# A change to a kernel

A Trainium2 kernel in Tile for eight cores. Each change is traced through the code before it is run; then its result is given, and at the end why.

## The inputs

From the reference program:

~~~python
D_MODEL = 1024
BATCH = 1
SEQ = 1024
DEPTH = 1
HEAD_DIM = 64
NSA_HEADS = 8
NSA_KV_HEADS = 2
SWA_HEADS = 8
SWA_KV_HEADS = 2
CMP_BLOCK = 32
CMP_STRIDE = 16
CMP_HIDDEN = 256
SLC_BLOCK = 64
N_SELECT = 16
NSA_WINDOW = 512
SWA_WINDOW = 128
Q_BLOCK = 128
RMS_EPS = 1e-6
NEG = -1e30
BIG = 1e30
NSA_WIDTH = NSA_HEADS * HEAD_DIM
SWA_WIDTH = SWA_HEADS * HEAD_DIM
KV_NSA = NSA_KV_HEADS * HEAD_DIM
KV_SWA = SWA_KV_HEADS * HEAD_DIM
SPLIT_SIZES = (NSA_WIDTH, 2 * KV_NSA, 2 * KV_NSA, 2 * KV_NSA, 3 * NSA_HEADS, NSA_WIDTH,
               SWA_WIDTH, 2 * KV_SWA, SWA_WIDTH, 2 * D_MODEL)
D_IN = sum(SPLIT_SIZES)
kernel_name = 'hybrid_nsa_swa_sink_gated_block'
_drawn_inputs = setup_float32
def setup_float32(seed: int = 0) -> dict:
    key = jax.random.key(0)
    ks = jax.random.split(key, 20)
    D, L, dh = D_MODEL, DEPTH, HEAD_DIM
    nrm = lambda k, shape, fan: jax.random.normal(k, shape, jnp.float32) * (fan ** -0.5)
    return {
        'x': jax.random.normal(ks[0], (BATCH, SEQ, D), jnp.float32),
        'c': jax.random.normal(ks[1], (BATCH, D), jnp.float32),
        'w_ada': nrm(ks[2], (L, D, 3 * D), D) * 0.5,
        'b_ada': 0.01 * jax.random.normal(ks[3], (L, 3 * D), jnp.float32),
        'g_pre': 1.0 + 0.05 * jax.random.normal(ks[4], (L, D), jnp.float32),
        'g_post': 1.0 + 0.05 * jax.random.normal(ks[5], (L, D), jnp.float32),
        'w_in': nrm(ks[6], (L, D, D_IN), D),
        'pe_cmp_k': 0.02 * jax.random.normal(ks[7], (L, CMP_BLOCK, dh), jnp.float32),
        'pe_cmp_v': 0.02 * jax.random.normal(ks[8], (L, CMP_BLOCK, dh), jnp.float32),
        'w_cmp_k1': nrm(ks[9], (L, CMP_BLOCK * dh, CMP_HIDDEN), CMP_BLOCK * dh),
        'w_cmp_k2': nrm(ks[10], (L, CMP_HIDDEN, dh), CMP_HIDDEN),
        'w_cmp_v1': nrm(ks[11], (L, CMP_BLOCK * dh, CMP_HIDDEN), CMP_BLOCK * dh),
        'w_cmp_v2': nrm(ks[12], (L, CMP_HIDDEN, dh), CMP_HIDDEN),
        'w_o_nsa': nrm(ks[13], (L, NSA_WIDTH, D), NSA_WIDTH),
        'w_o_swa': nrm(ks[14], (L, SWA_WIDTH, D), SWA_WIDTH),
        'w_out': nrm(ks[15], (L, D, D), D),
        'sinks': jax.random.normal(ks[16], (L, SWA_HEADS), jnp.float32),
    }
def setup_float32(seed=0):
    import zlib
    import numpy as np
    out = dict(_drawn_inputs(seed))
    spreads = {}
    factors = {'b_ada': 4.259, 'pe_cmp_k': 64.0, 'pe_cmp_v': 8.0}
    for name, (base, spread) in spreads.items():
        noise = np.random.default_rng([zlib.crc32(name.encode()), seed]).standard_normal(out[name].shape)
        drawn = base * np.exp(spread * noise) if base else spread * noise
        out[name] = __import__('jax').numpy.asarray(drawn.astype(out[name].dtype))
    for name, factor in factors.items():
        out[name] = (out[name] * factor).astype(out[name].dtype)
    return out
def setup_inputs():
    return {k: jnp.asarray(v).astype(jnp.bfloat16) for k, v in setup_float32(0).items()}
~~~

## The kernel

This version passes the check below. Parts that the changes do not touch are left out, as marked.

~~~python
import functools
import ml_dtypes
import numpy as np
import concourse.bass as bass
from concourse import mybir
from concourse.kernels.custom_comms.operand import DstId
from concourse.libnrt import get_dma_mask_from_physical, logical_to_physical_core_id
BF = mybir.dt.bfloat16
F32 = mybir.dt.float32
ACT = mybir.ActivationFunctionType
ALU = mybir.AluOpType
AX = mybir.AxisListType
N = 8
S = 1024
D = 1024
P = 128
# ... lines 17 to 19 left out
EPS = 1e-6
KA = 100
SINK = 64
# ... lines 23 to 29 left out
def _const_tables():
    i = np.arange(P)
    ident = np.eye(P)
# ... lines 33 to 45 left out
def _aug_tables():
# ... lines 47 to 49 left out
    for h in range(8):
        sl = 2.0 ** (-(h + 1))
# ... lines 52 to 71 left out
def _chip(arm):
    r = arm.logical % N
    base = arm.logical - r
    return r, [_phys(arm.node_id_4, base + t) for t in range(N)], int(arm) % 128
def _masks(me, cores, per):
    order = sorted(range(len(cores)), key=lambda t: bin(get_dma_mask_from_physical(me, cores[t])).count("1"))
    taken, out = 0, [0] * len(cores)
    for t in order:
        free = get_dma_mask_from_physical(me, cores[t]) & ~taken
        mine = [e for e in range(16) if free >> e & 1][:per]
        assert len(mine) == per
        out[t] = sum(1 << e for e in mine)
        taken |= out[t]
    return out
def kernel(tc, ins, outs):
    nc = tc.nc
    out = outs[0]
    w_in = ins["w_in"]
# ... lines 90 to 93 left out
    ET = mybir.EngineType
    with tc.sbuf_pool(name="sb", bufs=1) as sb, tc.sbuf_pool(name="wk", bufs=2) as wk, tc.psum_pool(
        name="ps", bufs=6
    ) as psA, tc.psum_pool(name="pso", bufs=2) as psO:
        def T(name, shape, dt=BF):
            return sb.tile(shape, dt, name=name)
        def bank():
            return psA.tile([P, 512], F32, name="bank", tag="bank")
        def tileO():
            return psO.tile([P, 512], F32, name="op", tag="op")
        xn_mine = T("xn_mine", [P, 4, 8, P])
# ... lines 105 to 107 left out
        gate_mine = T("gate_mine", [P, 1], F32)
        gate_all = T("gate_all", [P, 8, 1], F32)
        kraw = T("kraw", [P, S])
        ka = {b: T("ka_" + b, [P, S]) for b in ("s", "w", "b")}
        va = {b: T("va_" + b, [P, 8, 65]) for b in ("s", "w", "b")}
        gi_mine = T("gi_mine", [P, 8, 4], F32)
# ... lines 114 to 130 stand in the diff
            def transfer(arm, phys, mask, sem, pieces):
                to = DstId(rid=arm.pa.rid, pnc=phys % N)
                return bass.RemoteDMATransfer(
                    dma_engine_mask=mask,
                    pieces=[
                        ([src], [bass.Dst(dst, rid=to.rid, pnc=to.pnc, write_sem=sem.sem)]) for src, dst in pieces
                    ],
                )
            def exchange(build, local=None):
                for arm in tc.SwitchCoreId([ET.Pool], n=512):
                    r, cores, me = _chip(arm)
                    tr = build(arm, r, cores, me)
                    if tr:
                        cc.remote_dma_fused(tr, local_sem=local)
            x_h = T("x_h", [P, 4, D])
            xv = ins["x"][0].rearrange("(t p) d -> p t d", p=P)
# ... lines 147 to 150 left out
            nc.vector.memset(epsd[:, 0:1], EPS * D)
            nc.vector.memset(epsd[:, 1:2], EPS)
            warm = T("warm", [P, 1], F32)
            c1 = T("c1", list(c1_np.shape))
            w_ada = T("w_ada", [P, 8, 384])
            wav = ins["w_ada"][0].rearrange("(k p) c -> p k c", p=P)
            nc.sync.dma_start(out=x_h[:, 0:1, :], in_=xv[:, 0:1, :])
            nc.scalar.dma_start(out=c1[:, 0:384], in_=c1_d[:, 0:384])
            nc.scalar.dma_start(out=cT[:], in_=ins["c"][0].rearrange("(k p) -> p k", p=P))
            nc.scalar.activation(out=warm[:], in_=epsd[:, 0:1], func=ACT.Sqrt)
            nc.sync.dma_start(out=x_h[:, 1:2, :], in_=xv[:, 1:2, :])
            nc.sync.dma_start(out=x_h[:, 2:4, :], in_=xv[:, 2:4, :])
            pid = nc.sync.partition_id()
            nc.sync.dma_start(out=w_ada[:, :, 0:256], in_=wav[:, :, bass.ds(pid * 256, 256)])
            nc.sync.dma_start(out=bT[:, 0:2], in_=ins["b_ada"][0, bass.ds(pid * 256, 256)].rearrange("(j p) -> p j", p=P))
            ident = c1[:, 0:128]
# ... lines 167 to 185 left out
            kc = T("kc", [P, P])
# ... lines 187 to 197 left out
            def norm(i):
                xt = x_h[:, i, :]
                ss = wk.tile([P, 1], F32, name="ss", bufs=4)
                if i % 2 == 0:
                    junk = wk.tile([P, D], BF, name="junk", bufs=1)
# ... lines 203 to 213 left out
                for h in range(2):
                    tp = bank()
                    for k in range(4):
                        kk = 4 * h + k
                        nc.tensor.matmul(tp[:, k * P : (k + 1) * P], lhsT=x_h[:, i, kk * P : (kk + 1) * P], rhs=dg[:], start=True, stop=True)
                    dst = xn_mine[:, i, 4 * h : 4 * h + 4, :].rearrange("p k r -> p (k r)")
# ... lines 220 to 223 left out
                def send_xn(arm, r, cores, me):
                    pair = [cores[r], cores[r ^ 1]]
                    m = _masks(me, pair, 8)
                    src = xn_mine[:, i].rearrange("p k s -> p (k s)")
                    dst = xn_all[:, (r % 2) * 4 + i].rearrange("p k s -> p (k s)")
# ... lines 229 to 233 left out
            for _ in range(10):
# ... lines 235 to 237 left out
            mps = bank()
# ... lines 239 to 243 left out
            nc.vector.tensor_tensor(out=mod_mine[:], in0=mps[:, 0:2], in1=bT[:, 0:2], op=ALU.add)
            def send_mod(arm, r, cores, me):
                m = _masks(me, cores, 2)
                return [transfer(arm, cores[t], m[t], e1, [(mod_mine[:], mod_all[:, r, :])]) for t in range(N)]
            exchange(send_mod, loc)
            norm(2)
            norm(3)
            idle = bank()
            for _ in range(5):
                nc.tensor.matmul(idle[:], lhsT=ident, rhs=x_h[:, 0, 0:512], start=True, stop=True)
            nc.scalar.activation(out=warm[:], in_=xn_mine[:, 3, 7, 0:1], func=ACT.Tanh)
            nc.vector.tensor_copy(out=w_sb[:, 0, 128:130], in_=xn_mine[:, 3, 3, 126:128])
            nc.scalar.copy(out=w_sb[:, 0, 130:132], in_=xn_mine[:, 3, 7, 126:128])
            wload(128, 64, pid * 64)
            wload(192, 64, pid * 64 + 1816)
# ... lines 259 to 261 left out
            nc.sync.dma_start(out=pe[:, 0:64], in_=ins["pe_cmp_k"][0])
            nc.sync.dma_start(out=pe[:, 64:128], in_=ins["pe_cmp_v"][0])
            w1 = T("w1", [P, 32, 64])
            for kv, name in enumerate(("w_cmp_k1", "w_cmp_v1")):
                nc.sync.dma_start(
                    out=w1[64 * kv : 64 * kv + 64], in_=ins[name][0].rearrange("(t d) c -> d t c", t=32)
                )
            cc.wait_inc(e1, 16, acquire=[mod_all[:]])
            mod = mod_all[:].rearrange("p r j -> p (r j)")
            amul = T("amul", [P, 8], F32)
# ... lines 272 to 281 stand in the diff
                    op1=ALU.add,
                )
            shf = T("shf", [P, 8])
            nc.vector.tensor_copy(out=shf[:], in_=mod[:, 0:8])
            for k in range(8):
                nc.vector.tensor_scalar(
                    out=ws[:, k, 0:128], in0=w_sb[:, k, 0:128], scalar1=amul[:, k : k + 1], scalar2=None, op0=ALU.mult
                )
            pid_v = nc.vector.partition_id()
            bps = tileO()
            bc = T("bc", [P, 8], F32)
            def bias(j):
# ... lines 294 to 297 left out
            bias(0)
            idle = bank()
            for _ in range(5):
                nc.tensor.matmul(idle[:], lhsT=ident, rhs=x_h[:, 0, 0:512], start=True, stop=True)
# ... lines 302 to 304 left out
            cc.wait_inc(e0, 64, acquire=[xn_all[:]])
            def proj(j, h, between=None):
                ps = bank()
                for k in range(8):
                    if k == 4 and between:
                        between()
                    nc.tensor.matmul(
                        ps[:], lhsT=ws[:, k, j * P : (j + 1) * P], rhs=xn_all[:, 4 * h : 4 * h + 4, k, :], start=k == 0, stop=k == 7
                    )
                return ps
            kvT = T("kvT", [P, S])
            def values_of(h):
                vps = psO.tile([P, 4, 64], BF, name="vps", tag="op")
# ... lines 318 to 320 left out
                def send_kv(arm, r, cores, me):
# ... lines 322 to 325 left out
                    if b == 0:
                        pieces = [(kvT[:, hs], kraw[:, hs])]
                    else:
                        n = "swb"[b - 1]
                        vs = slice(4 * h, 4 * h + 4)
                        pieces = [
# ... lines 332 to 336 left out
            def kv_out(h, ps):
                m = h * 512 + (256 if h else 512)
                nc.vector.tensor_scalar(
                    out=kvT[:, h * 512 : m], in0=ps[:, 0 : m - h * 512], scalar1=bc[:, 0:1], scalar2=None, op0=ALU.add
                )
                if h:
                    nc.scalar.activation(out=kvT[:, m : m + 256], in_=ps[:, 256:512], func=ACT.Identity, bias=bc[:, 0:1])
            kv_out(0, proj(0, 0))
            kv_out(1, proj(0, 1, lambda: values_of(0)))
            bias(1)
            nc.vector.tensor_scalar(out=bc[:, 3:4], in0=bps[:, 1:2], scalar1=0.125, scalar2=None, op0=ALU.mult)
            peT = T("peT", [P, 32])
            hps = bank()
            hb = T("hb", [P, 2], F32)
            def hidden(col, n, rhs):
                for t in range(32):
                    for kv in range(2):
                        pr = slice(64 * kv, 64 * kv + 64)
                        nc.tensor.matmul(hps[pr, col : col + n], lhsT=w1[pr, t, :], rhs=rhs(pr, t), start=t == 0, stop=t == 31)
            def positions():
                pps = psO.tile([P, 32], BF, name="pps", tag="op")
                nc.tensor.transpose(pps[:], pe[:], c1[0:32, 0:32])
                nc.vector.tensor_copy(out=peT[:], in_=pps[:])
                hidden(64, 1, lambda pr, t: peT[pr, t : t + 1])
                nc.vector.tensor_copy(out=hb[:, 0:1], in_=hps[:, 64:65])
                nc.vector.tensor_scalar(out=hb[:, 1:2], in0=hps[:, 64:65], scalar1=0.5, scalar2=None, op0=ALU.mult)
            q2 = T("q2", [P, 2, S])
            qa, qb = q2[:, 0, :], q2[:, 1, :]
            for h in range(2):
                hs = slice(h * 512, (h + 1) * 512)
                ps = proj(1, h, None if h else lambda: values_of(1))
                if h == 0:
                    positions()
                nc.vector.tensor_scalar(
                    out=qa[0:64, hs], in0=ps[0:64, :], scalar1=0.125, scalar2=bc[0:64, 3:4], op0=ALU.mult, op1=ALU.add
                )
                nc.scalar.activation(out=qb[0:64, hs], in_=ps[64:128, :], func=ACT.Identity, scale=0.125, bias=bc[64:128, 3:4])
            zs = T("zs", [P, S])
            def z_half(h):
                ps = proj(2, h)
                thz = wk.tile([P, 512], BF, name="thz", bufs=1)
# ... lines 378 to 386 stand in the diff
                far = {"s": -1, "w": i - 4, "b": i - 1}[b]
                return [(j, "diag" if j == i else "far" if j == far else "") for j in range(lo, i + 1)]
            def row_max_unit(i, unit):
                qs = slice(i * P, (i + 1) * P)
                ps = bank()
                segs = []
                for u, (b, j, m, part) in enumerate(unit):
                    if segs and segs[-1][0] == b:
                        segs[-1][2] += 1
                        segs[-1][4].append(m)
                    else:
                        segs.append([b, u, 1, j, [m], part])
                for b, u0, n, j0, ms, _ in segs:
                    kt, _, qt = wb[b]
                    masked = [(u, m) for u, m in enumerate(ms) if m]
                    nc.tensor.matmul(
                        ps[:, u0 * P : (u0 + n) * P], lhsT=qt[0:KA, qs], rhs=kt[0:KA, j0 * P : (j0 + n) * P], start=True, stop=not masked
                    )
                    for x, (u, m) in enumerate(masked):
                        nc.tensor.matmul(
                            ps[:, (u0 + u) * P : (u0 + u + 1) * P],
                            lhsT=ident,
                            rhs=diag_s if m == "diag" else far_s,
                            start=False,
                            stop=x == len(masked) - 1,
                        )
                for b, u0, n, _, _, part in segs:
                    nc.vector.tensor_reduce(
                        out=pm[:, i, "swcb".index(b), part : part + 1], in_=ps[:, u0 * P : (u0 + n) * P], axis=AX.X, op=ALU.max, negate=True
                    )
            def row_max_units(i):
                blk = [("b", j, m, 0) for j, m in blocks("b", i)]
                for b in "ws":
                    bl = blocks(b, i)
                    if b == "s" and len(blk) % 4 and len(bl) > 4 - len(blk) % 4 and len(bl) <= 4:
                        blk += [None] * (4 - len(blk) % 4)
                    base = len(blk)
                    parts = [(base + u) // 4 for u in range(len(bl))]
                    for u, (j, m) in enumerate(bl):
                        blk.append((b, j, m, parts[u] - parts[0]))
                res = []
                for u in range(0, len(blk), 4):
                    res.append([x for x in blk[u : u + 4] if x])
                return res
            def put_max(i):
                nc.vector.tensor_reduce(out=negw[:, i, 64:68], in_=pm[:, i], axis=AX.X, op=ALU.min)
                ps = bank()
                nc.tensor.matmul(ps[0:68, 0:128], lhsT=negw[:, i, :], rhs=ident, start=True, stop=True)
                nc.scalar.copy(out=q2[64:68, :, i * P : (i + 1) * P], in_=ps[64:68, 0:128].unsqueeze(1).to_broadcast([4, 2, P]))
            def scores(unit):
                ps = bank()
                for u, (i, b, j, m, _, _) in enumerate(unit):
# ... lines 439 to 443 left out
                    else:
                        kt, _, qt = wb[b]
# ... lines 446 to 477 left out
            def finish_a(i):
                o4 = ops[i][:, 0:260].rearrange("p (b c) -> p b c", c=65)
                sm = wk.tile([P, 4], F32, name="sm")
                nc.vector.scalar_tensor_tensor(
                    out=sm[:], in0=o4[:, :, 64], scalar=1e-30, in1=gi[:, i, :], op0=ALU.max, op1=ALU.mult
                )
                rc = wk.tile([P, 4], F32, name="rc")
                nc.vector.reciprocal(out=rc[:], in_=sm[:])
                on = ons[i] = wk.tile([P, 4, 64], BF, name="on")
                nc.vector.tensor_tensor(
                    out=on[:], in0=o4[:, :, 0:64], in1=rc[:].unsqueeze(2).to_broadcast([P, 4, 64]), op=ALU.mult
                )
            ogT = T("ogT", [P, S])
            def finish_b(i):
                qs = slice(i * P, (i + 1) * P)
                on = ons.pop(i)
                tp = ops.pop(i)[:, 260:388]
                nc.tensor.matmul(tp[64:128, :], lhsT=on[:, 1, :], rhs=ident, start=True, stop=True)
                for n, b in enumerate((0, 2, 3)):
                    nc.tensor.matmul(tp[0:64, :], lhsT=on[:, b, :], rhs=ident, start=n == 0, stop=n == 2)
                nc.vector.tensor_tensor(out=ogT[:, qs], in0=tp, in1=zs[:, qs], op=ALU.mult)
            def merge(g):
                ps = bank()
                for c in range(4):
                    for k in range(8):
                        nc.tensor.matmul(
                            ps[:, c * P : (c + 1) * P],
                            lhsT=wm[:, k, (4 * g + c) * P : (4 * g + c + 1) * P],
                            rhs=hT[:, k, :],
# ... lines 507 to 525 stand in the diff
            gpost = T("gpost", [P, 8])
            def aug(dst, kind, n):
                nc.sync.dma_start(out=dst, in_=aug_d[bass.ds(pid, 1), kind, :, :n].rearrange("o r c -> (o r) c"))
            nc.vector.tensor_copy(out=qa[64:KA, 0:2], in_=vsend[64:KA, 7, 62:64])
# ... lines 530 to 535 stand in the diff
            aug(ka["w"][64:KA], 2, S)
            aug(ka["b"][64:KA], 3, S)
            nc.sync.dma_start(out=c1[:, 384:], in_=c1_d[:, 384:])
            nc.sync.dma_start(out=w_ada[:, :, 256:384], in_=wav[:, :, bass.ds(pid * 128 + 2048, 128)])
            nc.sync.dma_start(out=bT[:, 2:3], in_=ins["b_ada"][0, bass.ds(pid * 128 + 2048, 128)].rearrange("(j p) -> p j", p=P))
# ... lines 541 to 555 stand in the diff
            gx = T("gx", [P, 24], F32)
            nc.scalar.activation(out=gx[:], in_=gps[:, 0:24], func=ACT.Tanh, scale=0.5)
            nc.vector.tensor_scalar(out=gx[:], in0=gx[:], scalar1=0.25, scalar2=0.25, op0=ALU.mult, op1=ALU.add)
            nc.vector.tensor_scalar(out=gx[:], in0=gx[:], scalar1=1e-30, scalar2=None, op0=ALU.max)
            for c, j in ((0, 0), (2, 2), (3, 1)):
# ... lines 561 to 569 stand in the diff
                    nc.tensor.matmul(mps[:, 0:1], lhsT=w_ada[:, k, 256:384], rhs=cT[:, k : k + 1], start=k == 0, stop=k == 7)
                nc.vector.tensor_tensor(out=gate_mine[:], in0=mps[:, 0:1], in1=bT[:, 2:3], op=ALU.add)
                def send_gate(arm, r, cores, me):
                    m = _masks(me, cores, 2)
                    return [transfer(arm, cores[t], m[t], eg, [(gate_mine[:], gate_all[:, r, :])]) for t in range(N)]
                exchange(send_gate, loc)
            nsink = T("nsink", [P, 1], F32)
            nc.vector.tensor_scalar(out=nsink[:], in0=sink[:], scalar1=-1.0, scalar2=None, op0=ALU.mult)
            nc.vector.tensor_scalar(out=pm[:, :, 3, 3], in0=pm[:, :, 3, 3], scalar1=nsink[:], scalar2=None, op0=ALU.min)
            cc.wait_inc(e2, 32, acquire=[kraw[:]] + [ka[b][0:64, :] for b in ka] + [va[b][:] for b in va])
            kr = kraw[:].rearrange("p (b t) -> p b t", t=16)
            hidden(0, NCB, lambda pr, t: kr[pr, t // 16 : t // 16 + NCB, t % 16])
            hth = T("hth", [P, 64], F32)
            hsb = T("hsb", [P, 64], F32)
            nc.scalar.activation(out=hth[:, 0:NCB], in_=hps[:, 0:NCB], func=ACT.Tanh, scale=0.5, bias=hb[:, 1:2])
            nc.vector.tensor_scalar(out=hsb[:, 0:NCB], in0=hps[:, 0:NCB], scalar1=hb[:, 0:1], scalar2=None, op0=ALU.add)
            nc.vector.scalar_tensor_tensor(
                out=hid_mine[:, 0:NCB], in0=hth[:, 0:NCB], scalar=1.0, in1=hsb[:, 0:NCB], op0=ALU.add, op1=ALU.mult
            )
            def send_hid(arm, r, cores, me):
                mates = cores[r - r % 4 : r - r % 4 + 4]
                m = _masks(me, mates, 4)
                b = r % 4
                pieces = [
# ... lines 594 to 596 left out
                return [transfer(arm, mates[t], m[t], e5, pieces) for t in range(4)]
            exchange(send_hid, loc)
            gate_send()
            cc.wait_inc(
                loc,
                16 * 10,
                acquire_for_writing=[xn_mine[:], mod_mine[:], kvT[:], vsend[:], gate_mine[:], hid_mine[:], gi_mine[:]],
                block_collective=True,
            )
            wm = T("wm", [P, 8, 2 * D])
# ... lines 607 to 618 stand in the diff
                kcp = bank()
                for c in range(2):
                    nc.tensor.matmul(kcp[0:64, 0:NCB], lhsT=w2[:, 0, c, :], rhs=hid[:, c, 0:NCB], start=c == 0, stop=c == 1)
                for c in range(2):
                    nc.tensor.matmul(kcp[0:NCB, 64:128], lhsT=hid[:, c, 64 : 64 + NCB], rhs=w2[:, 1, c, :], start=c == 0, stop=c == 1)
                nc.vector.tensor_scalar(out=kc[0:64, :NCB], in0=kcp[0:64, 0:NCB], scalar1=0.5, scalar2=None, op0=ALU.mult)
                nc.scalar.mul(out=vc[0:NCB, 0:64], in_=kcp[0:NCB, 64:128], mul=0.5)
            def max_cmp():
                cps = bank()
                nc.tensor.matmul(cps[:, 0 : 8 * NCB], lhsT=ident, rhs=cm_s, start=True, stop=False)
                for t in range(8):
                    nc.tensor.matmul(
                        cps[:, t * NCB : (t + 1) * NCB], lhsT=qa[0:KA, t * P : (t + 1) * P], rhs=kc[0:KA, 0:NCB], start=False, stop=t == 7
# ... lines 632 to 635 left out
            row_max(0)
            bias(2)
            nc.vector.tensor_copy(out=bc[:, 2:3], in_=bps[:, 2:3])
            nc.vector.tensor_scalar(out=bc[:, 4:5], in0=bps[:, 2:3], scalar1=0.5, scalar2=None, op0=ALU.mult)
            for k in range(8):
# ... lines 641 to 647 stand in the diff
            due = {}
            step = 0
# ... lines 650 to 786 stand in the diff
~~~

## The check

Each version is built for the chip and then run in the instruction-level simulator with its race detector on. The run must end, and the outputs must be finite and agree with the reference within bounds. A version can fail by a data race, a semaphore race, a deadlock, NaN or inf, wrong values, a read of memory that it has not written, or a refusal by the build. The simulator fills memory that was never written with NaN and refuses most reads of bytes that still belong to an earlier tile. Tile gives a tile its slot at its first write; tiles of one tag take their slots in the order in which the code first writes them, while other ready work may be reordered; a deadlock over slots is found when the kernel is built.

## Change 1, to the kernel above

~~~diff
--- before.py
+++ after.py
@@ -114,17 +114,19 @@
         gi = T("gi", [P, 8, 4], F32)
         hid_mine = T("hid_mine", [P, 64])
         hid = T("hid", [P, 2, 128])
-        rec_a = T("rec_a", [P, 4, P])
-        rec_b = T("rec_b", [P, 4, P])
-        rec_o = T("rec_o", [P, 8, D])
+        rec_a = T("rec_a", [P, 2, 4, 64])
+        rec_b = T("rec_b", [P, 2, 4, 64])
+        rec_o = T("rec_o", [P, 2, 8, 512])
         shared = [xn_all[:], mod_all[:], gate_all[:], gi[:], kraw[:], hid[:], rec_a[:], rec_b[:], rec_o[:]]
         shared += [ka[b][0:64, :] for b in ka] + [va[b][:] for b in va]
-        def block_of(r):
-            return (r % 2) * 4 + r // 2
-        with tc.collective(replica_groups=[list(range(N))], shared_outs=shared, sems=12) as cc, tc.manual_schedule(
+        def row_of(r, ph):
+            return (r % 2) * 512 + ph * 256 + (r // 2) * 64
+        with tc.collective(replica_groups=[list(range(N))], shared_outs=shared, sems=14) as cc, tc.manual_schedule(
             engines={ET.SP, ET.PE}
         ):
-            e0, e1, eg, e2, e5, e3 = cc.sems[:6]
+            e0, e1, eg, e2, e5, _ = cc.sems[:6]
+            e3 = [cc.sems[5], cc.sems[12]]
+            loc4 = cc.sems[13]
             e4 = cc.sems[6:10]
             loc = cc.sems[10]
             eb = cc.sems[11]
@@ -272,10 +274,13 @@
             nc.vector.scalar_tensor_tensor(out=amul[:], in0=mod[:, 8:16], scalar=1.0, in1=gpre[:], op0=ALU.add, op1=ALU.mult)
             hT = T("hT", [P, 8, P])
             pid_p = nc.gpsimd.partition_id()
+            xn_halves = xn_mine[:].rearrange("p (f t) k (h r) -> p f t k h r", f=2, h=2)
             for k in range(8):
                 nc.gpsimd.tensor_scalar(
-                    out=hT[:, k, :],
-                    in0=xn_mine[:, bass.ds(pid_p // 2, 1), k, :].rearrange("p o r -> p (o r)"),
+                    out=hT[:, k, :].rearrange("p (f r) -> p f r", f=2),
+                    in0=xn_halves[:, :, bass.ds(pid_p // 4, 1), k, bass.ds((pid_p // 2) % 2, 1), :].rearrange(
+                        "p f o q r -> p (f o q) r"
+                    ),
                     scalar1=amul[:, k : k + 1],
                     scalar2=mod[:, k : k + 1],
                     op0=ALU.mult,
@@ -378,9 +383,9 @@
                 zl = wk.tile([P, 512], BF, name="zl", bufs=1)
                 nc.scalar.activation(out=thz[:], in_=ps[:], func=ACT.Tanh, scale=0.5, bias=bc[:, 4:5])
                 nc.scalar.activation(out=zl[:], in_=ps[:], func=ACT.Identity, bias=bc[:, 2:3])
-                nc.vector.scalar_tensor_tensor(
-                    out=zs[:, h * 512 : (h + 1) * 512], in0=thz[:], scalar=1.0, in1=zl[:], op0=ALU.add, op1=ALU.mult
-                )
+                zh = zs[:, h * 512 : (h + 1) * 512]
+                nc.gpsimd.tensor_tensor(out=zh, in0=thz[:], in1=zl[:], op=ALU.mult)
+                nc.gpsimd.tensor_tensor(out=zh, in0=zh, in1=zl[:], op=ALU.add)
             wb = {"s": (ka["s"], va["s"], qa), "w": (ka["w"], va["w"], qa), "b": (ka["b"], va["b"], qb)}
             def blocks(b, i):
                 lo = {"s": 0, "w": max(0, i - 4), "b": max(0, i - 1)}[b]
@@ -507,19 +512,23 @@
                             start=k == 0,
                             stop=k == 7,
                         )
-                nc.scalar.activation(out=mt_all[:, g, :], in_=ps[:], func=ACT.Tanh, scale=0.5)
-            mt_all = T("mt_all", [P, 4, 512])
+                nc.scalar.activation(out=mt_all[:, g].rearrange("p c r -> p (c r)"), in_=ps[:], func=ACT.Tanh, scale=0.5)
+            mt_all = T("mt_all", [P, 4, 4, P])
             def gate_row():
                 cc.wait_inc(eg, 16, acquire=[gate_all[:]])
                 gp = T("gp", [P, 8])
                 nc.vector.tensor_tensor(out=gp[:], in0=gate_all[:].rearrange("p r j -> p (r j)"), in1=gpost[:], op=ALU.mult)
-                for h in range(2):
-                    ps = bank()
-                    for k in range(4):
+                ps = bank()
+                for k in range(4):
+                    for h in range(2):
                         nc.tensor.matmul(
-                            ps[:, k * P : (k + 1) * P], lhsT=gp[:, 4 * h + k : 4 * h + k + 1].to_broadcast([P, P]), rhs=ident, start=True, stop=True
+                            ps[64 * h : 64 * h + 64, k * P : (k + 1) * P],
+                            lhsT=gp[:, 4 * h + k : 4 * h + k + 1].to_broadcast([P, 64]),
+                            rhs=ident,
+                            start=True,
+                            stop=True,
                         )
-                    nc.scalar.copy(out=grow[:, h * 512 : (h + 1) * 512], in_=ps[:])
+                nc.scalar.copy(out=grow[:], in_=ps[:])
             def row_max(i):
                 for u in row_max_units(i):
                     row_max_unit(i, u)
@@ -530,6 +539,8 @@
             nc.vector.tensor_copy(out=w_sb[:, 0, 256:258], in_=vsend[:, 7, 62:64])
             nc.vector.tensor_copy(out=w_sb[:, 0, 320:322], in_=vsend[:, 7, 62:64])
             nc.vector.tensor_copy(out=w_ada[:, 0, 256:258], in_=vsend[:, 7, 62:64])
+            sink = T("sink", [P, 1])
+            nc.sync.dma_start(out=sink[:], in_=ins["sinks"][0:1, bass.ds(pid, 1)].broadcast_to([P, 1]))
             aug(qa[64:KA], 0, S)
             aug(qb[64:KA], 0, S)
             aug(ka["s"][64:KA], 1, S)
@@ -541,15 +552,14 @@
             wload(256, 64, pid * 64 + 1304)
             wload(320, 64, pid * 64 + 2584)
             aug(kc[64:KA], 4, P)
-            nc.sync.dma_start(out=kc[96:97, SINK : SINK + 1], in_=ins["sinks"][0:1, bass.ds(pid, 1)])
-            sink = T("sink", [P, 1])
-            nc.sync.dma_start(out=sink[:], in_=ins["sinks"][0:1, bass.ds(pid, 1)].broadcast_to([P, 1]))
             w2 = T("w2", [P, 2, 2, 64])
             nc.sync.dma_start(out=w2[:, 0], in_=ins["w_cmp_k2"][0].rearrange("(c p) d -> p c d", p=P))
             nc.sync.dma_start(out=w2[:, 1], in_=ins["w_cmp_v2"][0].rearrange("(c p) d -> p c d", p=P))
             cmt = T("cmt", [P, S])
             nc.sync.dma_start(out=cmt[:], in_=cmt_d[:, :])
             nc.sync.dma_start(out=gpost[:], in_=ins["g_post"][0].rearrange("(k p) -> p k", p=P))
+            nc.sync.dma_start(out=kc[96:97, SINK : SINK + 1], in_=ins["sinks"][0:1, bass.ds(pid, 1)])
+            xres = T("xres", [P, 2, 512])
             gps = bank()
             for k in range(8):
                 nc.tensor.matmul(gps[:, 0:24], lhsT=hT[:, k, :], rhs=wg[:, k, :], start=k == 0, stop=k == 7)
@@ -561,9 +571,16 @@
                 nc.vector.reciprocal(out=gi_mine[:, :, c], in_=gx[:, 8 * j : 8 * j + 8])
             def send_branch(arm, r, cores, me):
                 m = _masks(me, cores, 2)
-                return [transfer(arm, cores[t], m[t], eb, [(gi_mine[:, t, :], gi[:, block_of(r), :])]) for t in range(N)]
+                res = []
+                for t in range(N):
+                    pieces = []
+                    for ph in range(2):
+                        r0 = row_of(r, ph)
+                        pieces.append((gi_mine[64 * ph : 64 * ph + 64, t, :], gi[r0 % P : r0 % P + 64, r0 // P, :]))
+                    res.append(transfer(arm, cores[t], m[t], eb, pieces))
+                return res
             exchange(send_branch, loc)
-            grow = T("grow", [P, D])
+            grow = T("grow", [P, 512])
             def gate_send():
                 mps = bank()
                 for k in range(8):
@@ -607,12 +624,18 @@
             woa = T("woa", [P, 4, D])
             wob = T("wob", [P, 4, D])
             wout = T("wout", [P, 8, D])
+            xg = ins["x"][0].rearrange("(f g p) c -> g p f c", f=2, g=4)
             nc.vector.tensor_copy(out=wm[:, 0, 0:2], in_=hid_mine[:, 60:62])
             nc.vector.tensor_copy(out=wm[:, 0, 2:3], in_=gate_mine[:])
             for h in range(2):
                 nc.sync.dma_start(out=wm[:, :, h * D : (h + 1) * D], in_=wv[:, :, 3096 + h * D : 3096 + (h + 1) * D])
             nc.sync.dma_start(out=woa[:], in_=ins["w_o_nsa"][0].rearrange("(k p) d -> p k d", p=P))
             nc.sync.dma_start(out=wob[:], in_=ins["w_o_swa"][0].rearrange("(k p) d -> p k d", p=P))
+            for h in range(2):
+                nc.sync.dma_start(
+                    out=xres[64 * h : 64 * h + 64],
+                    in_=xg[bass.ds(pid // 2, 1), :, :, h * 512 : (h + 1) * 512].rearrange("o p f c -> (o p) f c"),
+                )
             nc.sync.dma_start(out=wout[:], in_=ins["w_out"][0].rearrange("(k p) d -> p k d", p=P))
             def finish_cmp():
                 cc.wait_inc(e5, 16, acquire=[hid[:]])
@@ -641,7 +664,112 @@
                 nc.scalar.mul(out=ws[:, k, 256:384], in_=w_sb[:, k, 256:384], mul=amul[:, k : k + 1])
             z_half(0)
             put_max(0)
-            row_max(1)
+            row_max(4)
+            mt = mt_all[:].rearrange("p g c r -> p (g c) r")
+            yss = T("yss", [P, 2, 2], F32)
+            yb0 = T("yb0", [P, 2], F32)
+            yrs = T("yrs", [P, 2], F32)
+            yg = T("yg", [P, 2, 2, 256])
+            fin = T("fin", [P, 2, 2, 256])
+            us = [T(f"u{ph}", [P, 8, 64]) for ph in range(2)]
+            def output_u(ph):
+                cc.wait_inc(e3[ph], 16, acquire=[rec_a[:, ph], rec_b[:, ph]])
+                for h in range(2):
+                    ya, yb = bank(), bank()
+                    for dst, w, rec in ((ya, woa, rec_a), (yb, wob, rec_b)):
+                        for c in range(4):
+                            for k in range(4):
+                                nc.tensor.matmul(
+                                    dst[:, c * 64 : (c + 1) * 64],
+                                    lhsT=w[:, k, (4 * h + c) * P : (4 * h + c + 1) * P],
+                                    rhs=rec[:, ph, k, :],
+                                    start=k == 0,
+                                    stop=k == 3,
+                                )
+                    t12 = []
+                    for n, src in enumerate((ya, yb)):
+                        t = wk.tile([P, 4, 64], BF, name=f"t{n}")
+                        t12.append(t)
+                        nc.vector.scalar_tensor_tensor(
+                            out=t[:],
+                            in0=mt[:, 8 * n + 4 * h : 8 * n + 4 * h + 4, 64 * ph : 64 * ph + 64],
+                            scalar=1.0,
+                            in1=src[:, 0:256].rearrange("p (c r) -> p c r", c=4),
+                            op0=ALU.add,
+                            op1=ALU.mult,
+                        )
+                    nc.vector.tensor_tensor(out=us[ph][:, 4 * h : 4 * h + 4, :], in0=t12[0][:], in1=t12[1][:], op=ALU.add)
+            def output_y(ph):
+                yo = [bank() for _ in range(2)]
+                for kk in range(2):
+                    for n in range(2):
+                        for k in range(4 * kk, 4 * kk + 4):
+                            for h in range(2):
+                                c0 = h * 512 + n * 256
+                                nc.tensor.matmul(
+                                    yo[n][64 * h : 64 * h + 64, 0:256],
+                                    lhsT=us[ph][:, k, :],
+                                    rhs=wout[:, k, c0 : c0 + 256],
+                                    start=k == 0,
+                                    stop=k == 7,
+                                )
+                for n in range(2):
+                    jk = wk.tile([P, 256], BF, name="jk")
+                    nc.scalar.activation(out=jk[:], in_=yo[n][:, 0:256], func=ACT.Square, scale=0.5, accum_out=yss[:, ph, n : n + 1])
+                for n in range(2):
+                    nc.vector.tensor_tensor(out=yg[:, ph, n, :], in0=yo[n][:, 0:256], in1=grow[:, n * 256 : (n + 1) * 256], op=ALU.mult)
+            def output_fin(ph):
+                ysum = wk.tile([P, 1], F32, name="ysum")
+                nc.vector.tensor_tensor(out=ysum[:], in0=yss[:, ph, 0:1], in1=yss[:, ph, 1:2], op=ALU.add)
+                for h in range(2):
+                    nc.vector.tensor_scalar(
+                        out=yb0[64 * h : 64 * h + 64, ph : ph + 1],
+                        in0=ysum[64 - 64 * h : 128 - 64 * h],
+                        scalar1=4.0 / D,
+                        scalar2=4.0 * EPS,
+                        op0=ALU.mult,
+                        op1=ALU.add,
+                    )
+                nc.scalar.activation(out=yrs[:, ph : ph + 1], in_=ysum[:], func=ACT.Sqrt, bias=yb0[:, ph : ph + 1], scale=4.0 / D)
+                nc.vector.reciprocal(out=yrs[:, ph : ph + 1], in_=yrs[:, ph : ph + 1])
+                for n in range(2):
+                    sl = slice(n * 256, (n + 1) * 256)
+                    nc.vector.scalar_tensor_tensor(
+                        out=fin[:, ph, n, :], in0=yg[:, ph, n, :], scalar=yrs[:, ph : ph + 1], in1=xres[:, ph, sl], op0=ALU.mult, op1=ALU.add
+                    )
+                    def send_out(arm, r, cores, me):
+                        m = _masks(me, [cores[0]], 8)[0]
+                        return [transfer(arm, cores[0], m, e4[2 * ph + n], [(fin[:, ph, n, :], rec_o[:, ph, r, sl])])]
+                    exchange(send_out, loc4)
+            def store(ph):
+                for arm in tc.SwitchCoreId([ET.Pool, ET.SP], n=512):
+                    r, cores, me = _chip(arm)
+                    if r == 0:
+                        for n in range(2):
+                            sl = slice(n * 256, (n + 1) * 256)
+                            cc.wait_inc(e4[2 * ph + n], 64, acquire=[rec_o[:, ph, :, sl]])
+                            for h in range(2):
+                                for e in range(2):
+                                    c0 = h * 512 + n * 256
+                                    nc.sync.dma_start(
+                                        out=out[0, e * 512 + ph * 256 : e * 512 + ph * 256 + 256, c0 : c0 + 256].rearrange(
+                                            "(g p) c -> p g c", g=4
+                                        ),
+                                        in_=rec_o[64 * h : 64 * h + 64, ph].rearrange("p (g e) c -> p e g c", e=2)[:, e, :, sl],
+                                    )
+            def send_o(ph):
+                def build(arm, r, cores, me):
+                    m = _masks(me, cores, 2)
+                    pr = slice(64 * (r % 2), 64 * (r % 2) + 64)
+                    res = []
+                    for t in range(N):
+                        rows = slice(row_of(t, ph), row_of(t, ph) + 64)
+                        pieces = [(ogT[0:64, rows], rec_a[pr, ph, r // 2, :]), (ogT[64:128, rows], rec_b[pr, ph, r // 2, :])]
+                        res.append(transfer(arm, cores[t], m[t], e3[ph], pieces))
+                    return res
+                exchange(build)
+            SEQ = [0, 4, 1, 5, 2, 6, 3, 7]
+            POS = {i: n for n, i in enumerate(SEQ)}
             AHEAD = 2
             LAG = 2
             pending = []
@@ -650,137 +778,68 @@
             def drain(keep):
                 while len(pending) > keep:
                     unit, pt = pending.pop(0)
-                    for x in [x for x in due if due[x] <= step or any(x == y[0] - 2 for y in unit)]:
+                    for x in [x for x in due if due[x] <= step or any(POS[x] == POS[y[0]] - 2 for y in unit)]:
                         del due[x]
                         finish_b(x)
+                        if POS[x] == 3:
+                            send_o(0)
                     values(unit, pt)
                     for x in unit:
                         if x[1] == "c":
                             due[x[0]] = step + 2
-            for i in range(8):
-                blk = [(i - 1, "c", 0, "", True, True)] if i > 1 else []
+            for pos, i in enumerate(SEQ):
+                blk = [(SEQ[pos - 1], "c", 0, "", True, True)] if pos > 1 and pos != 4 else []
                 for b in "wsb":
                     bl = blocks(b, i)
                     blk += [(i, b, j, m, u == 0, u == len(bl) - 1) for u, (j, m) in enumerate(bl)]
-                if i in (1, 7):
-                    blk.append((7 if i == 7 else 0, "c", 0, "", True, True))
+                if pos in (1, 3, 7):
+                    blk.append((0 if pos == 1 else i, "c", 0, "", True, True))
                 units = [blk[u : u + 4] for u in range(0, len(blk), 4)]
-                ahead = row_max_units(i + AHEAD) if i + AHEAD < 8 else []
+                nxt = SEQ[pos + AHEAD] if pos + AHEAD < 8 else None
+                ahead = row_max_units(nxt) if nxt is not None else []
                 for n, unit in enumerate(units):
+                    if pos == 1 and n == 0:
+                        put_max(SEQ[0])
+                        put_max(SEQ[1])
                     pt = scores(unit)
-                    if i == 1 and n == 0:
-                        put_max(0)
-                        put_max(1)
-                    if n == 0 and 1 < i + 1 < 8:
-                        put_max(i + 1)
+                    if n == 0 and 0 < pos < 7:
+                        put_max(SEQ[pos + 1])
                     take = len(ahead) if n == len(units) - 1 else -(-len(ahead) // (len(units) - n))
                     for u in ahead[:take]:
-                        row_max_unit(i + AHEAD, u)
+                        row_max_unit(nxt, u)
                     ahead = ahead[take:]
                     drain(LAG - 1)
                     pending.append((unit, pt))
                     step += 1
-                    if i == 0:
-                        put_max(1)
+                    if pos == 0:
+                        put_max(SEQ[1])
                         finish_cmp()
                         z_half(1)
                         max_cmp()
                         cc.wait_inc(eb, 16, acquire=[gi[:]])
-                    if i == 5 and n == 0:
+                    if n == 1 and pos in (2, 3, 4):
+                        merge(pos - 2)
+                    if pos == 4 and n == 0:
                         gate_row()
-                    if i >= 6 and n == 1:
-                        merge(i - 6)
+                    if pos == 5 and n == 1:
+                        merge(3)
+                    if pos == 7 and n == 0:
+                        output_u(0)
             drain(1)
             step += 1
             for x in list(due):
-                if x < 7:
+                if x != SEQ[7]:
                     del due[x]
                     finish_b(x)
             drain(0)
-            merge(2)
-            finish_b(7)
-            def send_o(arm, r, cores, me):
-                m = _masks(me, cores, 2)
-                pr = slice(64 * (r % 2), 64 * (r % 2) + 64)
-                res = []
-                for t in range(N):
-                    rows = slice(block_of(t) * P, (block_of(t) + 1) * P)
-                    res.append(
-                        transfer(
-                            arm, cores[t], m[t], e3, [(ogT[0:64, rows], rec_a[pr, r // 2, :]), (ogT[64:128, rows], rec_b[pr, r // 2, :])]
-                        )
-                    )
-                return res
-            exchange(send_o)
-            merge(3)
-            nc.scalar.activation(out=warm[:], in_=mt_all[:, 3, 0:1], func=ACT.Sqrt, scale=0.0)
-            cc.wait_inc(e3, 16, acquire=[rec_a[:], rec_b[:]])
-            u = T("u", [P, 8, P])
-            uf = u[:].rearrange("p k r -> p (k r)")
-            for h in range(2):
-                ya, yb = bank(), bank()
-                for c in range(4):
-                    for dst, w, rec in ((ya, woa, rec_a), (yb, wob, rec_b)):
-                        for k in range(4):
-                            nc.tensor.matmul(
-                                dst[:, c * P : (c + 1) * P],
-                                lhsT=w[:, k, (4 * h + c) * P : (4 * h + c + 1) * P],
-                                rhs=rec[:, k, :],
-                                start=k == 0,
-                                stop=k == 3,
-                            )
-                sl = slice(h * 512, (h + 1) * 512)
-                t1 = wk.tile([P, 512], BF, name="t1")
-                t2 = wk.tile([P, 512], BF, name="t2")
-                nc.vector.scalar_tensor_tensor(out=t1[:], in0=mt_all[:, h, :], scalar=1.0, in1=ya[:], op0=ALU.add, op1=ALU.mult)
-                nc.vector.scalar_tensor_tensor(out=t2[:], in0=mt_all[:, 2 + h, :], scalar=1.0, in1=yb[:], op0=ALU.add, op1=ALU.mult)
-                nc.vector.tensor_tensor(out=uf[:, sl], in0=t1[:], in1=t2[:], op=ALU.add)
-            yo = [bank() for _ in range(4)]
-            for kk in range(2):
-                for h in range(4):
-                    for k in range(4 * kk, 4 * kk + 4):
-                        nc.tensor.matmul(
-                            yo[h][:, 0:256], lhsT=u[:, k, :], rhs=wout[:, k, h * 256 : (h + 1) * 256], start=k == 0, stop=k == 7
-                        )
-            yss = T("yss", [P, 4], F32)
-            jk = wk.tile([P, D], BF, name="junk", bufs=1)
-            yg = T("yg", [P, 4, 256])
-            fin = T("fin", [P, D])
-            yb0 = T("yb0", [P, 2], F32)
-            for h in range(4):
-                sl = slice(h * 256, (h + 1) * 256)
-                nc.scalar.activation(out=jk[:, sl], in_=yo[h][:, 0:256], func=ACT.Square, scale=0.5, accum_out=yss[:, h : h + 1])
-                if h == 2:
-                    nc.vector.tensor_tensor(out=yb0[:, 0:1], in0=yss[:, 0:1], in1=yss[:, 1:2], op=ALU.add)
-                    nc.vector.tensor_tensor(out=yb0[:, 0:1], in0=yb0[:, 0:1], in1=yss[:, 2:3], op=ALU.add)
-                    nc.vector.tensor_scalar(out=yb0[:, 1:2], in0=yb0[:, 0:1], scalar1=4.0 / D, scalar2=4.0 * EPS, op0=ALU.mult, op1=ALU.add)
-                if h < 3:
-                    nc.vector.tensor_tensor(out=yg[:, h, :], in0=yo[h][:, 0:256], in1=grow[:, sl], op=ALU.mult)
-            yrs = T("yrs", [P, 1], F32)
-            nc.scalar.activation(out=yrs[:], in_=yss[:, 3:4], func=ACT.Sqrt, bias=yb0[:, 1:2], scale=4.0 / D)
-            nc.vector.reciprocal(out=yrs[:], in_=yrs[:])
-            for n in range(4):
-                sl = slice(n * 256, (n + 1) * 256)
-                if n == 3:
-                    nc.vector.tensor_tensor(out=yg[:, 3, :], in0=yo[3][:, 0:256], in1=grow[:, sl], op=ALU.mult)
-                nc.vector.scalar_tensor_tensor(
-                    out=fin[:, sl], in0=yg[:, n, :], scalar=yrs[:], in1=x_h[:, bass.ds(pid_v // 2, 1), sl].rearrange("p o c -> p (o c)"), op0=ALU.mult, op1=ALU.add
-                )
-                def send_out(arm, r, cores, me):
-                    if r == 0:
-                        return []
-                    m = _masks(me, [cores[0]], 8)[0]
-                    return [transfer(arm, cores[0], m, e4[n], [(fin[:, sl], rec_o[:, block_of(r), sl])])]
-                exchange(send_out)
-            for arm in tc.SwitchCoreId([ET.Pool, ET.SP], n=512):
-                r, cores, me = _chip(arm)
-                if r == 0:
-                    for n in range(2):
-                        sl = slice(n * 512, (n + 1) * 512)
-                        nc.sync.dma_start(out=out[0, 0:P, sl], in_=fin[:, sl])
-                    for n in range(4):
-                        sl = slice(n * 256, (n + 1) * 256)
-                        cc.wait_inc(e4[n], 56, acquire=[rec_o[:, :, sl]])
-                        nc.sync.dma_start(
-                            out=out[0, P:, sl].rearrange("(t p) d -> p t d", p=P), in_=rec_o[:, 1:, sl]
-                        )
+            finish_b(SEQ[7])
+            send_o(1)
+            nc.scalar.activation(out=warm[:], in_=ogT[:, 7 * P : 7 * P + 1], func=ACT.Sqrt, scale=0.0)
+            output_y(0)
+            output_fin(0)
+            output_u(1)
+            output_y(1)
+            output_fin(1)
+            store(0)
+            store(1)
+            cc.wait_inc(loc4, 64, acquire_for_writing=[fin[:]], block_collective=True)
~~~

### Trace

1. Hunks in order.
- Tiles: `rec_a`/`rec_b` become [P,2,4,64] and `rec_o` [P,2,8,512]. `row_of` replaces `block_of`. Sems go from 12 to 14: `e3` is 5 and 12, `loc4` is 13.
- `hT` is gathered on Pool from two 64-row pieces.
- `z_half` uses two Pool ops on `zs`.
- `mt_all` becomes 4-D. `gate_row` uses one bank in two partition halves.
- The `sink` loads move. `xres` is new.
- `send_branch` sends two pieces per target. `grow` is [P,512].
- The main loop runs in `SEQ` order. The output is split into two phases, with `store` and a final `loc4` wait.

2. Row map. For r=5, ph=1: 512+256+128=896. Within the odd half the local row is 384, which is tile 3, half 0. The gather takes tile f*2+pid//4 = 2+1 = 3 and half (5//2)%2 = 0, which agrees. For r=2, ph=0: row 64, tile 0, half 1, also agreeing. `hT` columns are therefore f*64+row. Both Pool views are [P,2,64] in SBUF with f32 scalars, which is legal. Merging `(f o q)` is only a stride over f, since o and q have size 1.

3. Does `gi` land in the right place? `gi_mine[64*ph : 64*ph+64, t, :]` goes to `gi[r0 % P : +64, r0 // P, :]`. For r=5, ph=1 that is partitions 0..63, block 7, as required; together the eight cores cover all 1024 rows. Could two pieces per transfer disturb `cc.wait_inc(eb, 16`? The old `send_o` had two pieces per transfer and met a wait of 16 with 8 senders on 2 engines each. The count therefore follows engines, not pieces, and 16 stands.

4. `z_half`: thz*zl+zl equals (thz+1)*zl. The operands are bf16 in SBUF, so the ban on Pool touching PSUM is not met. The Trainium skill's GPSIMD page warns that consecutive Pool instructions are not a barrier between cores, but the second op reads only the partitions its own core wrote, and Tile orders the pair. The extra bf16 rounding is about 2^-9 of |zl|, the size of the rounding `thz` already has.

5. `gate_row`: for each k, h=0 writes partitions 0..63 and h=1 writes 64..127 of one bank. Every matmul has start and stop set, so nothing accumulates across a cleared bit. With a broadcast lhsT and `ident`, out[m,j]=gp[j]. So `grow[64h.., k*128+j]` holds gate column h*512+k*128+j, as `output_y` expects.

6. Loads. The `kc[96:97, ...]` DMA still follows `aug(kc[64:KA], 4, P)`, and `sink` is still loaded before `nsink`. For `xres`: `xv` is sliced t=0..3 with no core offset, and the old residual took tile pid//2, so x holds 512 rows per core. Then `(f g p)` gives p=64 and row f*256+g*64+p, the local row of `row_of`. Both halves of `xres` are written before `output_fin` reads them.

7. Row maxima. Before the loop, `row_max(0)`, `put_max(0)` and `row_max(4)` run. At pos 0, nxt=1, so block 1's maxima are taken; then `put_max(4)`, `finish_cmp`, `max_cmp`. At pos 1, `put_max(0)` and `put_max(4)` precede `scores`, so block 4 and block 0's "c" see the compressed maximum; then `put_max(1)`. At pos 4, `put_max(6)` follows the maxima taken at pos 3 (nxt=SEQ[5]=6). At pos 6 comes `put_max(7)`, with maxima from pos 5. Every block has its maximum before its scores.

8. Does each "c" occur once? Block 0 is at the end of pos 1, 4 at the start of pos 2, 1 at the start of pos 3, 5 at the end of pos 3. Pos 4 skips its prefix. Blocks 2, 6 and 3 start pos 5, 6 and 7, and 7 ends pos 7. All eight are covered once.

9. Can the two "op" slots lock? Block 1 (POS 2) needs the slot of block 0. Its first unit is (4,c),(1,w)..., and before `values` the drain finishes x with POS 0. That x is in `due`, since (0,c) went in the previous unit. Pos 3 frees 4, pos 4 frees 1, pos 5 frees 5, pos 6 frees 2, pos 7 frees 6. No third tile is needed. Lines 446 to 477 are left out, so where `finish_a` is called is not visible; `values` itself is unchanged.

10. Is `send_o(0)` early enough and complete? It follows `finish_b(5)`, at the latest in pos 5's first drained unit, after 0, 4 and 1. Phase 0 covers rows 0..255 and 512..767, exactly blocks 0, 1, 4, 5. Later `finish_b` calls write other columns of `ogT`. `output_u(0)` waits at pos 7, after the send in program order on every core. `e3[0]` gets 8*2=16, and `e3[1]` is separate, so neither phase can meet the other's wait.

11. Merge. Pos 2 has 1+2+2+2=7 entries, two units; pos 4 has 3+3+2=8, two units; pos 3 and 5 have more. So `merge(0..3)` all run before pos 7. `mt[:, 8n+4h : +4, 64ph : +64]` is chunks 0..7 for a, 8..15 for b, with phase columns as in step 2.

12. PSUM in the tail. `output_u` finishes each c group before the next starts, so a cleared bit only loses unused state. `output_y` interleaves h=0 and h=1 groups in one bank. The Trainium skill's PSUM page says `first_mm` clears the bank only on the quadrants written, and that groups in different quadrants are independent. Partitions 0..63 and 64..127 are such quadrants. `yo` lives until Square and the `grow` product; each of `output_u` and `output_y` wants at most four banks of six.

13. Norm. Partitions 64h+row hold half a row's square sum. `yb0` takes the opposite half times 4/D plus 4*EPS, and the Sqrt adds the own half: the old total. The shifted `tensor_scalar` has one SBUF tensor input, starts at 0 or 64, and both halves of `yb0` are written. Operands of `fin` start at partition 0.

14. Output. `rec_o[:, ph, r, sl]` receives [P,256] from each of 8 cores on 8 engines, so 64, as `cc.wait_inc(e4[2*ph+n], 64`. Core 0 now sends to itself, as `send_mod` did. In `store`, r=2g+e gives rows e*512+ph*256+g*64+p, and columns h*512+n*256: shapes [64,4,256] on both sides.

15. Would `loc4` reach 64? There are four exchanges, so 16 each is needed, yet each uses only 8 engines. Counting the `loc` exchanges gives four xn, one mod, two kv, branch, hid and gate: ten for 160. Those whose masks are printed all use 16 engines, so they do not separate 16 per call from one per engine. The Trainium skill's overview says DMA semaphores must increment by 16, which favours 64; how the fused send counts locally is not printed. This remains the open point.

16. Space: `xres` +2 KiB, `jk` +1 KiB, `grow` -1 KiB, `t0`/`t1` -2 KiB. There is essentially no growth.

17. Weighing: no printed line leads to a failure. If one came, it would be a hang at the last `loc4` wait, on every schedule. The riskiest new access is the `rec_a[:, ph]` read at pos 7, closed by `cc.wait_inc(e3[ph], 16, ...)`. The forecast is a pass.

Verdict before the run: it passes the check (chance of passing: 73 in 100).

### Result

The version deadlocked.

~~~text
concourse.bass_interp.DeadlockException: Deadlock detected!
 Core 5 deadlocked waiting for Sem97 (barrier_Pool_Activation_PE_DVE_SP_release), sem=0 is_ge 1 in instruction I-31787
 Core 5 deadlocked waiting for Sem97 (barrier_Pool_Activation_PE_DVE_SP_release), sem=0 is_ge 1 in instruction I-31785
~~~

## Trying a fix

Step 15 left this count open. Core 5's two printed waits, on Sem97 for the barrier's release, fit a Pool held in the closing `loc4` wait, although that line is not shown. Four `send_out` calls on 8 engines each give 32, never 64. The announced total must be 32.

~~~diff
--- before.py
+++ after.py
@@ -843,3 +843,3 @@
             store(0)
             store(1)
-            cc.wait_inc(loc4, 64, acquire_for_writing=[fin[:]], block_collective=True)
+            cc.wait_inc(loc4, 32, acquire_for_writing=[fin[:]], block_collective=True)
~~~

Each fused send should add one to `loc4` per engine in its mask, so four sends on 8 engines reach exactly 32 on every core, core 0 included. The ten waits' worth on `loc` fits the same rule, since the printed masks there use 16 engines. The remote side keeps 64 per `e4` slot. No space or order changes; what remains is a value or race fault that the hang hid, which weighs little. Chance of passing: 85 in 100.

The patched version passed the check.

The run confirms that `loc4` reaches 32 and that no second fault shows in the simulator; it does not show how the left-out masks of `loc` count, and the patched version was not run on a chip. The patch cures the fault: the wait stays, with its true total, and nothing of the change is given up. The forecast's "ten waits' worth on `loc`" is ten sends' worth: one wait covers them. No other printed total needs mending.

## Why change 1 failed

The rule comes from the code's own counts: a masked send adds one to its local semaphore for each DMA engine it uses. Where the masks of one call together use sixteen engines, as in each printed send into `loc`, that looks like sixteen per call; `send_out` has one target and a mask of eight.

Before the change `exchange(send_out)` named no local semaphore, so no wait written in the kernel depended on this count. The new wait has `block_collective=True` and runs on Pool, so a total out of reach keeps Pool from the end of the kernel.

With 32, the total of all four sends, `fin` is protected until they have finished. By the same count a chip would hang too (not run): the Trainium skill's hang page lists an unsatisfiable semaphore wait as a cause.

The trace in hindsight. Step 15 found the place and then chose the wrong side. It set "yet each uses only 8 engines" against the Trainium skill's overview rule that DMA semaphores increment by 16, and said this "favours 64". That rule was stretched to masked remote sends without a check.

Step 3 had already concluded "The count therefore follows engines, not pieces", and step 14 counted 8 senders by 8 engines as 64. The removed `cc.wait_inc(e4[n], 56` is seven senders by eight engines, a number that sixteen per send cannot give. Those are counts at the receiver, but the printed `loc` sends fit one per engine as well, so one per engine agreed with all the printed counts, and the patched version passed with it.

Step 17 named the right wait as the place where a hang would come, yet called the read of `rec_a` the riskiest access and forecast a pass. The totals of steps 10 and 14 for `e3` and `e4` hold.

To carry over. When a change adds a local-semaphore wait for masked remote sends, multiply the calls by the engines in each call's masks; a constant of sixteen per call holds only where the masks together use sixteen engines.
